# A change to a kernel

A Trainium2 kernel in Tile. Each change is traced through the code before it is run; then its result is given, and at the end why.

## The inputs

From the reference program:

~~~python
D_MODEL = 1024
BATCH = 1
SEQ = 1024
DEPTH = 1
CHUNK = 64
Q_BLOCK = 128
A_HEADS = 8
A_HEAD_DIM = D_MODEL // 16
A_WIDTH = A_HEADS * A_HEAD_DIM
POOL_WINDOWS = (2, 4, 8, 16)
POOL_GROUPS = len(POOL_WINDOWS)
POOL_WIDTH = D_MODEL // 4
POOL_GROUP_DIM = POOL_WIDTH // POOL_GROUPS
CONV_WIDTH = D_MODEL // 4
CONV_K = 3
N_BRANCH = 3
MIX_WIDTH = A_WIDTH + POOL_WIDTH + CONV_WIDTH
D_FF = 4 * D_MODEL
RMS_EPS = 1e-6
NEG_INF = -1e30
IN_COLS = 3 * A_WIDTH + A_HEADS + POOL_WIDTH + 3 * CONV_WIDTH + N_BRANCH * D_MODEL
kernel_name = 'hybrid_fox_pool_conv_block'
_drawn_inputs = setup_inputs
def setup_inputs(seed: int = 0) -> dict:
    key = jax.random.key(seed)
    ks = jax.random.split(key, 20)
    def nrm(k, shape, std):
        return jax.random.normal(k, shape, jnp.float32) * std
    d = D_MODEL
    branch_row_scale = jnp.concatenate([
        jnp.full((A_WIDTH,), A_WIDTH ** -0.5, jnp.float32),
        jnp.full((POOL_WIDTH,), POOL_WIDTH ** -0.5, jnp.float32),
        jnp.full((CONV_WIDTH,), CONV_WIDTH ** -0.5, jnp.float32)])
    return {
        'x': nrm(ks[0], (BATCH, SEQ, d), 1.0),
        'c': nrm(ks[1], (BATCH, d), 1.0),
        'w_ada': nrm(ks[2], (DEPTH, d, 6 * d), 0.5 * d ** -0.5),
        'b_ada': nrm(ks[3], (DEPTH, 6 * d), 0.02),
        'g_mix_pre': 1.0 + nrm(ks[4], (DEPTH, d), 0.05),
        'g_mix_post': 1.0 + nrm(ks[5], (DEPTH, d), 0.05),
        'g_ff_pre': 1.0 + nrm(ks[6], (DEPTH, d), 0.05),
        'g_ff_post': 1.0 + nrm(ks[7], (DEPTH, d), 0.05),
        'w_in': nrm(ks[8], (DEPTH, d, IN_COLS), d ** -0.5),
        'b_f': 3.0 + nrm(ks[9], (DEPTH, A_HEADS), 0.1),
        'w_pool': nrm(ks[10], (DEPTH, POOL_GROUPS, POOL_GROUP_DIM, POOL_GROUP_DIM), POOL_GROUP_DIM ** -0.5),
        'pool_scale': 1.0 + nrm(ks[11], (DEPTH, POOL_WIDTH), 0.1),
        'conv_w': nrm(ks[12], (DEPTH, CONV_K, CONV_WIDTH), CONV_K ** -0.5),
        'w_branch': nrm(ks[13], (DEPTH, MIX_WIDTH, d), 1.0) * branch_row_scale[None, :, None],
        'w_out': nrm(ks[14], (DEPTH, d, d), d ** -0.5),
        'w_ff1': nrm(ks[15], (DEPTH, d, D_FF), d ** -0.5),
        'w_ff2': nrm(ks[16], (DEPTH, D_FF, d), D_FF ** -0.5),
    }
def setup_inputs(seed=0):
    import zlib
    import numpy as np
    out = dict(_drawn_inputs(seed))
    spreads = {}
    factors = {'g_mix_post': 3.491,
     'g_ff_pre': 3.494,
     'g_ff_post': 4.117,
     'b_f': 64.0,
     'pool_scale': 3.445}
    for name, (base, spread) in spreads.items():
        noise = np.random.default_rng([zlib.crc32(name.encode()), seed]).standard_normal(out[name].shape)
        drawn = base * np.exp(spread * noise) if base else spread * noise
        out[name] = __import__('jax').numpy.asarray(drawn.astype(out[name].dtype))
    for name, factor in factors.items():
        out[name] = (out[name] * factor).astype(out[name].dtype)
    return out
~~~

## The kernel

This version passes the check below.

~~~python
from contextlib import ExitStack
import concourse.bass as bass
import concourse.tile as tile
from concourse import mybir
from concourse.masks import make_identity
from concourse._compat import with_exitstack
F32 = mybir.dt.float32
F32R = mybir.dt.float32r
BF16 = mybir.dt.bfloat16
AF = mybir.ActivationFunctionType
ALU = mybir.AluOpType
P = 128
S = 1024
D = 1024
KT = D // P
NT = S // P
NH = 8
DH = 64
HALF = 512
DFF = 4096
NF = DFF // P
EPS = 1e-6
NEG = -1e30
VA = 4 * DH + NH
VB = 4 * DH
CH = 2
C_BADA, C_GMPRE, C_GMPOST, C_GFPRE, C_GFPOST, C_PS, C_CW = 0, 48, 56, 64, 72, 80, 82
N_COLS = 88
@with_exitstack
def kernel_body(
    ctx: ExitStack,
    tc: tile.TileContext,
    x: bass.AP,
    c: bass.AP,
    w_ada: bass.AP,
    cols: bass.AP,
    b_f: bass.AP,
    w_in: bass.AP,
    w_vf: bass.AP,
    w_pool: bass.AP,
    w_branch: bass.AP,
    w_out: bass.AP,
    w_ff1: bass.AP,
    w_ff2: bass.AP,
    out: bass.AP,
):
    nc = tc.nc
    V, A, G, T = nc.vector, nc.scalar, nc.gpsimd, nc.tensor
    const = ctx.enter_context(tc.tile_pool(name="const", bufs=1))
    small = ctx.enter_context(tc.tile_pool(name="small", bufs=4))
    big = ctx.enter_context(tc.tile_pool(name="big", bufs=1))
    psum = ctx.enter_context(tc.tile_pool(name="psum", bufs=1, space=bass.MemoryType.PSUM))
    dram = ctx.enter_context(tc.tile_pool(name="dram", bufs=1, space=bass.MemoryType.DRAM))
    BUFS = {"H": 16, "B": 16, "M": 8, "raw": 2, "whi": 2, "wlo": 2, "G": 4}
    PBUFS = {"mm": 3, "s": 2, "pt": 2, "av": 1}
    uid = [0]
    def sb(tag, dtype=F32, shape=(P, 1024), name=None):
        uid[0] += 1
        return big.tile(list(shape), dtype, tag=tag, name=f"{name or tag}_{uid[0]}", bufs=BUFS[tag])
    def ps(tag, shape=(P, HALF)):
        uid[0] += 1
        return psum.tile(list(shape), F32, tag=tag, name=f"ps_{tag}_{uid[0]}", bufs=PBUFS[tag])
    def f32(ap):
        return ap.bitcast(F32)
    def split(hi, lo, src):
        A.activation(hi, src, AF.Copy)
        V.tensor_tensor(out=lo, in0=src, in1=f32(hi), op=ALU.subtract)
    def load_w(src):
        raw = sb("raw", name="wr")
        nc.sync.dma_start(raw, src)
        hi = sb("whi", F32R)
        lo = sb("wlo", F32R)
        split(hi, lo, raw)
        return hi, lo
    colt = const.tile([P, N_COLS], F32, name="colt")
    nc.sync.dma_start(colt, cols)
    cb = sb("G", name="cb")
    nc.sync.dma_start(cb, c.broadcast_to([P, D]))
    x_t = [None] * NT
    def load_x(t):
        x_t[t] = sb("B", name="x")
        nc.sync.dma_start(x_t[t], x[t])
    for t in range(4):
        load_x(t)
    ident = const.tile([P, P], F32, name="ident")
    make_identity(nc, ident)
    identb = const.tile([P, P], BF16, name="identb")
    V.tensor_copy(identb, ident)
    maskb = const.tile([P, P], BF16, name="maskb")
    G.memset(maskb, 0.0)
    G.affine_select(out=maskb, in_=maskb, compare_op=ALU.is_ge, fill=NEG, base=0,
                    pattern=[[-1, P]], channel_multiplier=1)
    misc = sb("B", name="misc")
    tri = misc[:, 0:P]
    G.memset(tri, 1.0)
    G.affine_select(out=tri, in_=tri, compare_op=ALU.is_ge, fill=0.0, base=0,
                    pattern=[[1, P]], channel_multiplier=-1)
    ones = misc[:, P:2 * P]
    G.memset(ones, 1.0)
    junk = const.tile([P, D], BF16, name="junk")
    bfb = const.tile([P, NH], F32, name="bfb")
    nc.sync.dma_start(bfb, b_f.broadcast_to([P, NH]))
    modc = const.tile([P, 48], F32, name="modc")
    am = const.tile([P, 8], F32, name="am")
    af = const.tile([P, 8], F32, name="af")
    inv = const.tile([P, 2, 16], F32, name="inv")
    for i in range(16):
        G.memset(inv[:, :, i:i + 1], float(i + 1))
    for g in range(4):
        r0 = (g % 2) * 64
        sl = inv[r0:r0 + 64, g // 2, :]
        V.tensor_scalar(sl, sl, float(2 << g), None, op0=ALU.min)
    V.reciprocal(inv, inv)
    br_d = dram.tile([KT, P, S], F32, name="br_d")
    x2_d = dram.tile([NT, P, D], F32, name="x2_d")
    nck_d = dram.tile([NH, S], F32, name="nck_d")
    gr_d = dram.tile([2, D], F32, name="gr_d")
    sg = sb("G", name="sgc")
    A.activation(sg, cb, AF.Sigmoid)
    V.tensor_tensor(out=cb, in0=cb, in1=sg, op=ALU.mult)
    def ada(i, tag):
        w = sb(tag, name="wa")
        nc.sync.dma_start(w, w_ada[i])
        V.tensor_tensor_reduce(out=junk, in0=w, in1=cb, scale=1.0, scalar=colt[:, C_BADA + i:C_BADA + i + 1],
                               op0=ALU.mult, op1=ALU.add, accum_out=modc[:, i:i + 1])
    def rstd(ssq, r):
        n = ssq.shape[-1]
        v = small.tile([P, n], F32, tag="rv", name="rv")
        u = small.tile([P, n], F32, tag="ru", name="ru")
        V.tensor_scalar(v, ssq, 1.0 / D, EPS, op0=ALU.mult, op1=ALU.add)
        A.activation(u, v, AF.Sqrt)
        V.reciprocal(r, u)
        V.tensor_tensor(out=u, in0=v, in1=r, op=ALU.mult)
        V.tensor_tensor(out=u, in0=u, in1=r, op=ALU.mult)
        V.tensor_scalar(u, u, -0.5, 1.5, op0=ALU.mult, op1=ALU.add)
        V.tensor_tensor(out=r, in0=r, in1=u, op=ALU.mult)
    ssq = const.tile([P, NT], F32, name="ssq")
    rs0 = const.tile([P, NT], F32, name="rs0")
    hT = [[sb("H", F32R, name=f"hT{k}{i}") for i in range(2)] for k in range(KT)]
    wv = [None] * KT
    fl = const.tile([P, NT, NH], F32, name="fl")
    vS = [None] * NT
    def norm_half(hf):
        for t in range(4 * hf, 4 * hf + 4):
            A.activation(junk, x_t[t], AF.Square, accum_out=ssq[:, t:t + 1])
        sl = slice(4 * hf, 4 * hf + 4)
        rstd(ssq[:, sl], rs0[:, sl])
        for t in range(4 * hf, 4 * hf + 4):
            if hf == 0:
                V.tensor_scalar(x_t[t], x_t[t], rs0[:, t:t + 1], None, op0=ALU.mult)
            else:
                G.tensor_scalar(x_t[t], x_t[t], rs0[:, t:t + 1], 0.0, op0=ALU.mult, op1=ALU.add)
    def hT_half(hf, k):
        p = ps("pt")
        for i in range(4):
            T.transpose(p[:, i * P:(i + 1) * P], x_t[4 * hf + i][:, k * P:(k + 1) * P], ident)
        h = sb("G", name="h32", shape=(P, HALF))
        A.activation(h, p, AF.Identity, bias=modc[:, k:k + 1], scale=am[:, k:k + 1])
        cs = slice(hf * HALF, (hf + 1) * HALF)
        split(hT[k][0][:, cs], hT[k][1][:, cs], h)
    def v_chains(hf):
        ts_ = range(4 * hf, 4 * hf + 4)
        tags = {0: ["mm", "mm", "mm", "s"], 1: ["s", "av", "mm", "mm"]}
        for part in range(2):
            c0, n = (0, VA) if part == 0 else (VA, VB)
            for t in ts_:
                p = ps(tags[part][t % 4])
                tk = slice(t * P, (t + 1) * P)
                for k in range(KT):
                    wh, wl = wv[k][:, 0, c0:c0 + n], wv[k][:, 1, c0:c0 + n]
                    hh, hl = hT[k][0][:, tk], hT[k][1][:, tk]
                    T.matmul(p[:, :n], hh, wh, start=(k == 0), stop=False)
                    T.matmul(p[:, :n], hh, wl, start=False, stop=False)
                    T.matmul(p[:, :n], hl, wh, start=False, stop=(k == KT - 1))
                if part == 0:
                    vS[t] = sb("B", F32R, (P, NH, 2, DH), name="vS")
                    V.tensor_tensor(out=fl[:, t, :], in0=p[:, VB:VA], in1=bfb, op=ALU.add)
                hs = slice(4 * part, 4 * part + 4)
                pv = p[:, 0:VB].rearrange("p (h d) -> p h d", h=4)
                A.activation(vS[t][:, hs, 0, :], pv, AF.Copy)
                V.tensor_tensor(out=vS[t][:, hs, 1, :], in0=pv, in1=f32(vS[t][:, hs, 0, :]), op=ALU.subtract)
    norm_half(0)
    for k in range(KT):
        ada(8 + k, "B")
        ada(k, "B")
        V.scalar_tensor_tensor(out=am[:, k:k + 1], in0=modc[:, 8 + k:9 + k], scalar=1.0,
                               in1=colt[:, C_GMPRE + k:C_GMPRE + k + 1], op0=ALU.add, op1=ALU.mult)
        raw = sb("raw", name="wvr", shape=(P, VA + VB))
        nc.sync.dma_start(raw, w_vf[k])
        wv[k] = sb("M", F32R, (P, 2, VA + VB), name="wv")
        split(wv[k][:, 0, :], wv[k][:, 1, :], raw)
        hT_half(0, k)
    for t in range(4, 8):
        load_x(t)
    v_chains(0)
    norm_half(1)
    for k in range(KT):
        hT_half(1, k)
    v_chains(1)
    NFL = NT * NH
    flat = fl.rearrange("p t h -> p (t h)")
    e1, s1, s2, q1, lff, pre_f = (misc[:, 256 + i * NFL:256 + (i + 1) * NFL] for i in range(6))
    ncr = misc[:, 640:640 + P]
    V.tensor_scalar(s1, flat, -1.0, None, op0=ALU.mult)
    V.tensor_tensor(out=s1, in0=s1, in1=flat, op=ALU.min)
    A.activation(e1, s1, AF.Exp)
    V.tensor_scalar(s1, e1, 2.0, None, op0=ALU.add)
    V.reciprocal(s1, s1)
    V.tensor_tensor(out=s1, in0=s1, in1=e1, op=ALU.mult)
    V.tensor_tensor(out=s2, in0=s1, in1=s1, op=ALU.mult)
    V.tensor_scalar(q1, s2, 2.0 / 17, 2.0 / 15, op0=ALU.mult, op1=ALU.add)
    for d in (13, 11, 9, 7, 5, 3, 1):
        V.tensor_tensor(out=q1, in0=q1, in1=s2, op=ALU.mult)
        V.tensor_scalar(q1, q1, 2.0 / d, None, op0=ALU.add)
    V.tensor_tensor(out=q1, in0=q1, in1=s1, op=ALU.mult)
    lf = lff.rearrange("p (t h) -> p t h", h=NH)
    V.tensor_scalar(lff, flat, 0.0, None, op0=ALU.min)
    V.tensor_tensor(out=lff, in0=lff, in1=q1, op=ALU.subtract)
    pre = pre_f.rearrange("p (t h) -> p t h", h=NH)
    V.memset(pre[:, 0, :], 0.0)
    for t in range(1, NT):
        V.tensor_tensor(out=pre[:, t, :], in0=pre[:, t - 1, :], in1=lf[:, t - 1, :], op=ALU.add)
    pc = ps("av")
    T.matmul(pc[:, :NFL], tri, lff, start=True, stop=False)
    T.matmul(pc[:, :NFL], ones, pre_f, start=False, stop=True)
    cum = const.tile([P, NT, NH], F32, name="cum")
    V.tensor_copy(cum.rearrange("p t h -> p (t h)"), pc[:, :NFL])
    pr = ps("pt")
    T.transpose(pr[:NFL, :P], cum.rearrange("p t h -> p (t h)"), ident)
    V.tensor_scalar(ncr[:NFL], pr[:NFL, :P], -1.0, None, op0=ALU.mult)
    nc.sync.dma_start(nck_d.rearrange("h (t k) -> t h k", k=P), ncr[:NFL, :])
    def gemm_T(wts, rhs, ks, hf, tag):
        p = ps(tag)
        cs = slice(hf * HALF, (hf + 1) * HALF)
        wh, wl = wts
        n = len(ks)
        for i, (kw, kr) in enumerate(ks):
            a, b = wh[:, kw * P:(kw + 1) * P], wl[:, kw * P:(kw + 1) * P]
            r0, r1 = rhs[kr][0][:, cs], rhs[kr][1][:, cs]
            T.matmul(p, a, r0, start=(i == 0), stop=False)
            T.matmul(p, a, r1, start=False, stop=False)
            T.matmul(p, b, r0, start=False, stop=(i == n - 1))
        return p
    K8 = [(k, k) for k in range(KT)]
    def proj(m, evac):
        wts = load_w(w_in[m])
        for hf in range(2):
            evac(gemm_T(wts, hT, K8, hf, "mm"), hf, slice(hf * HALF, (hf + 1) * HALF))
    A0, B0 = slice(0, 64), slice(64, 128)
    def qk_pair(p):
        QS = [sb("M", F32R, name="qs") for _ in range(2)]
        KH = [sb("M", F32R, name="kh") for _ in range(2)]
        KL = sb("M", F32R, name="kl")
        def ev_q(pp, hf, cs):
            for h, (own, oth) in enumerate(((A0, B0), (B0, A0))):
                A.activation(QS[h][own, cs], pp[own], AF.Copy, scale=0.125)
                V.scalar_tensor_tensor(out=QS[h][oth, cs], in0=pp[own], scalar=0.125,
                                       in1=f32(QS[h][own, cs]), op0=ALU.mult, op1=ALU.subtract)
        def ev_k(pp, hf, cs):
            for h, (own, oth) in enumerate(((A0, B0), (B0, A0))):
                A.activation(KH[h][own, cs], pp[own], AF.Copy)
                A.activation(KH[h][oth, cs], pp[own], AF.Copy)
                V.tensor_tensor(out=KL[own, cs], in0=pp[own], in1=f32(KH[h][own, cs]), op=ALU.subtract)
        proj(2 * p, ev_q)
        proj(2 * p + 1, ev_k)
        return QS, KH, KL
    def attention(p, QS, KH, KL):
        att = sb("M", name="att")
        for h in range(2):
            hd = 2 * p + h
            own = (A0, B0)[h]
            nck = sb("M", name="nck")
            nc.sync.dma_start(nck, nck_d[hd:hd + 1, :].broadcast_to([P, S]))
            for cq in range(4):
                Pt = []
                for i in (2 * cq, 2 * cq + 1):
                    L = (i + 1) * P
                    pr_ = sb("B", name="prob")
                    if i % 2 == 0:
                        G.memset(pr_[:, L:L + P], 0.0)
                    mx = small.tile([P, 1], F32, tag="mx", name="mx")
                    qs = slice(i * P, (i + 1) * P)
                    npc = (L + HALF - 1) // HALF
                    for pc_ in range(npc):
                        c0 = pc_ * HALF
                        n = min(HALF, L - c0)
                        nn = max(n, 256)
                        s = ps("s")
                        last = pc_ == npc - 1
                        T.matmul(s[:, :nn], QS[h][:, qs], KH[h][:, c0:c0 + nn], start=True, stop=False)
                        T.matmul(s[:, :nn], QS[h][own, qs], KL[own, c0:c0 + nn], start=False, stop=not last)
                        if last:
                            T.matmul(s[:, n - P:n], identb, maskb, start=False, stop=True)
                        V.tensor_tensor_reduce(out=pr_[:, c0:c0 + n], in0=s[:, :n], in1=nck[:, c0:c0 + n],
                                               scale=1.0, scalar=(-3e38 if pc_ == 0 else mx),
                                               op0=ALU.add, op1=ALU.max, accum_out=mx)
                    cq_ = cum[:, i, hd:hd + 1]
                    V.tensor_tensor(out=mx, in0=mx, in1=cq_, op=ALU.add)
                    V.tensor_tensor(out=mx, in0=cq_, in1=mx, op=ALU.subtract)
                    sm = small.tile([P, 1], F32, tag="sm", name="sm")
                    A.activation(pr_[:, :L], pr_[:, :L], AF.Exp, bias=mx, scale=1.0, accum_out=sm)
                    V.reciprocal(sm, sm)
                    G.tensor_scalar(pr_[:, :L], pr_[:, :L], sm, 0.0, op0=ALU.mult, op1=ALU.add)
                    Pt.append(pr_)
                av = ps("av")
                nj = 2 * cq + 2
                for j0 in range(0, nj, 2):
                    pt = ps("pt")
                    for jj in range(2):
                        for qq in range(2):
                            o = jj * 256 + qq * P
                            T.transpose(pt[:, o:o + P], Pt[qq][:, (j0 + jj) * P:(j0 + jj + 1) * P], ident)
                    PT = sb("B", F32R, (P, 2, HALF), name="PT")
                    split(PT[:, 0, :], PT[:, 1, :], pt)
                    for jj in range(2):
                        j = j0 + jj
                        st = vS[j][:, hd, :, :].rearrange("p a d -> p (a d)")
                        for pp in range(2):
                            T.matmul(av[:, :256], st, PT[:, pp, jj * 256:(jj + 1) * 256],
                                     start=(j == 0 and pp == 0), stop=(j == nj - 1 and pp == 1))
                tmp = small.tile([64, 256], F32, tag="t256", name="avt", bufs=1)
                A.activation(tmp, av[B0, :256], AF.Copy)
                V.tensor_tensor(out=att[own, cq * 256:(cq + 1) * 256], in0=av[A0, :256], in1=tmp, op=ALU.add)
        nc.sync.dma_start(br_d[p], att)
    def pool_unit(m):
        u, sA, sB = sb("G", name="pu"), sb("G", name="psa"), sb("G", name="psb")
        def ev(pp, hf, cs):
            A.activation(u[:, cs], pp, AF.Copy)
        proj(8 + m, ev)
        src, cur = u, sA
        sums = {}
        for g in range(2 * m + 2):
            w = 1 << g
            V.tensor_copy(cur[:, 0:w], src[:, 0:w])
            V.tensor_tensor(out=cur[:, w:], in0=src[:, w:], in1=src[:, :S - w], op=ALU.add)
            sums[g] = cur
            src, cur = cur, (sB if cur is sA else sA)
        pm = sums[2 * m]
        for r in range(2):
            g = 2 * m + r
            rows = slice(r * 64, r * 64 + 64)
            sm_, o_ = sums[g][rows], pm[rows]
            V.tensor_tensor(out=o_[:, 0:16], in0=sm_[:, 0:16], in1=inv[rows, m, :], op=ALU.mult)
            V.tensor_tensor(out=o_[:, 0:16], in0=o_[:, 0:16], in1=u[rows, 0:16], op=ALU.subtract)
            V.scalar_tensor_tensor(out=o_[:, 16:], in0=sm_[:, 16:], scalar=1.0 / (2 << g),
                                   in1=u[rows, 16:], op0=ALU.mult, op1=ALU.subtract)
        wp = sb("raw", name="wp", shape=(P, DH))
        nc.sync.dma_start(wp, w_pool[2 * m:2 * m + 2].rearrange("g c d -> (g c) d"))
        wpb = sb("whi", name="wpb", shape=(P, P))
        G.memset(wpb, 0.0)
        for r in range(2):
            rows = slice(r * 64, r * 64 + 64)
            V.tensor_copy(wpb[rows, rows], wp[rows, :])
        o = sb("G", name="po")
        for hf in range(2):
            cs = slice(hf * HALF, (hf + 1) * HALF)
            pp = ps("mm")
            T.matmul(pp, wpb, pm[:, cs], start=True, stop=True)
            A.activation(o[:, cs], pp, AF.Copy, scale=colt[:, C_PS + m:C_PS + m + 1])
        nc.sync.dma_start(br_d[4 + m], o)
    def conv_unit(m):
        u = sb("G", name="cu")
        y = sb("G", name="cy")
        def ev_h(pp, hf, cs):
            A.activation(u[:, cs], pp, AF.Copy)
        def ev_c(pp, hf, cs):
            V.tensor_tensor(out=u[:, cs], in0=pp, in1=u[:, cs], op=ALU.mult)
        def ev_b(pp, hf, cs):
            if hf == 0:
                cw = [colt[:, C_CW + 3 * m + j:C_CW + 3 * m + j + 1] for j in range(3)]
                V.tensor_scalar(y, u, cw[2], None, op0=ALU.mult)
                for d in (1, 2):
                    V.scalar_tensor_tensor(out=y[:, d:], in0=u[:, :S - d], scalar=cw[2 - d], in1=y[:, d:],
                                           op0=ALU.mult, op1=ALU.add)
            V.tensor_tensor(out=y[:, cs], in0=pp, in1=y[:, cs], op=ALU.mult)
        proj(10 + 3 * m, ev_h)
        proj(11 + 3 * m, ev_c)
        proj(12 + 3 * m, ev_b)
        nc.sync.dma_start(br_d[6 + m], y)
    def gate(j, b):
        sg_ = sb("G", name="sig")
        def ev(pp, hf, cs):
            A.activation(sg_[:, cs], pp, AF.Sigmoid)
        proj(16 + 3 * j + b, ev)
        return sg_
    ada_rest = list(range(16, 48))
    def more_ada(n):
        for _ in range(n):
            if ada_rest:
                ada(ada_rest.pop(0), "raw")
    qk = qk_pair(0)
    attention(0, *qk)
    pool_unit(0)
    more_ada(4)
    pool_unit(1)
    more_ada(4)
    qk = qk_pair(1)
    attention(1, *qk)
    conv_unit(0)
    more_ada(8)
    qk = qk_pair(2)
    attention(2, *qk)
    conv_unit(1)
    more_ada(8)
    qk = qk_pair(3)
    attention(3, *qk)
    more_ada(8)
    for k in range(KT):
        V.scalar_tensor_tensor(out=af[:, k:k + 1], in0=modc[:, 32 + k:33 + k], scalar=1.0,
                               in1=colt[:, C_GFPRE + k:C_GFPRE + k + 1], op0=ALU.add, op1=ALU.mult)
    for i, (g0, c0) in enumerate(((16, C_GMPOST), (40, C_GFPOST))):
        gc = const.tile([P, 8], F32, name=f"gc{i}")
        V.tensor_tensor(out=gc, in0=modc[:, g0:g0 + 8], in1=colt[:, c0:c0 + 8], op=ALU.mult)
        pg = ps("pt")
        T.transpose(pg[:8, :P], gc, ident)
        gr = sb("G", shape=(8, P), name="gr")
        V.tensor_copy(gr, pg[:8, :P])
        nc.sync.dma_start(gr_d[i:i + 1, :].rearrange("o (j p) -> (o j) p", p=P), gr)
    br = [None] * KT
    def load_br(k):
        raw = sb("raw", name="brr")
        nc.sync.dma_start(raw, br_d[k])
        hi, lo = sb("B", F32R, name="brh"), sb("B", F32R, name="brl")
        split(hi, lo, raw)
        br[k] = (hi, lo)
    mg = []
    KB = {0: [(k, k) for k in range(4)], 1: [(4, 4), (5, 5)], 2: [(6, 6), (7, 7)]}
    for j in range(KT):
        sig = {b: gate(j, b) for b in (1, 2, 0)}
        if j == 0:
            for k in (4, 5, 6, 7, 0, 1, 2, 3):
                load_br(k)
        wts = load_w(w_branch[j])
        m = sb("M", name="mg")
        tmp = sb("G", name="mt")
        for hf in range(2):
            cs = slice(hf * HALF, (hf + 1) * HALF)
            pp = gemm_T(wts, br, KB[1], hf, "s")
            V.tensor_tensor(out=m[:, cs], in0=pp, in1=sig[1][:, cs], op=ALU.mult)
            pp = gemm_T(wts, br, KB[2], hf, "pt")
            V.tensor_tensor(out=tmp[:, cs], in0=pp, in1=sig[2][:, cs], op=ALU.mult)
            V.tensor_tensor(out=m[:, cs], in0=m[:, cs], in1=tmp[:, cs], op=ALU.add)
            pp = gemm_T(wts, br, KB[0], hf, "s")
            V.tensor_tensor(out=tmp[:, cs], in0=pp, in1=sig[0][:, cs], op=ALU.mult)
            V.tensor_tensor(out=m[:, cs], in0=m[:, cs], in1=tmp[:, cs], op=ALU.add)
        mg.append(m)
    wo = []
    for k in range(KT):
        raw = sb("raw", name="wor")
        nc.sync.dma_start(raw, w_out[k])
        hi, lo = sb("H", F32R, name="woh"), sb("H", F32R, name="wol")
        split(hi, lo, raw)
        wo.append((hi, lo))
    gmb = sb("G", name="gmb")
    nc.sync.dma_start(gmb, gr_d[0:1, :].broadcast_to([P, D]))
    ssy = const.tile([P, NT, 2], F32, name="ssy")
    ssy1 = const.tile([P, NT], F32, name="ssy1")
    rsy = const.tile([P, NT], F32, name="rsy")
    ss2 = const.tile([P, NT], F32, name="ss2")
    rs2 = const.tile([P, NT], F32, name="rs2")
    h2T = [None] * KT
    for tp in range(4):
        xs = []
        for t in (2 * tp, 2 * tp + 1):
            tk = slice(t * P, (t + 1) * P)
            xt = sb("raw" if tp % 2 == 0 else "G", name="x2")
            nc.sync.dma_start(xt, x[t])
            mh = sb("whi", F32R, (P, KT, P), name="mh")
            ml = sb("wlo", F32R, (P, KT, P), name="ml")
            for k in range(KT):
                split(mh[:, k, :], ml[:, k, :], mg[k][:, tk])
            pss = []
            for n in range(2):
                p = ps("mm" if t % 2 == 0 else "s")
                ns = slice(n * HALF, (n + 1) * HALF)
                for k in range(KT):
                    T.matmul(p, mh[:, k, :], wo[k][0][:, ns], start=(k == 0), stop=False)
                    T.matmul(p, mh[:, k, :], wo[k][1][:, ns], start=False, stop=False)
                    T.matmul(p, ml[:, k, :], wo[k][0][:, ns], start=False, stop=(k == KT - 1))
                A.activation(junk[:, ns], p, AF.Square, accum_out=ssy[:, t, n:n + 1])
                pss.append(p)
            V.tensor_tensor(out=ssy1[:, t:t + 1], in0=ssy[:, t, 0:1], in1=ssy[:, t, 1:2], op=ALU.add)
            rstd(ssy1[:, t:t + 1], rsy[:, t:t + 1])
            for n in range(2):
                ns = slice(n * HALF, (n + 1) * HALF)
                y = sb("G", shape=(P, HALF), name="yt")
                V.scalar_tensor_tensor(out=y, in0=pss[n], scalar=rsy[:, t:t + 1], in1=gmb[:, ns],
                                       op0=ALU.mult, op1=ALU.mult)
                V.tensor_tensor(out=xt[:, ns], in0=xt[:, ns], in1=y, op=ALU.add)
            nc.sync.dma_start(x2_d[t], xt)
            A.activation(junk, xt, AF.Square, accum_out=ss2[:, t:t + 1])
            rstd(ss2[:, t:t + 1], rs2[:, t:t + 1])
            V.tensor_scalar(xt, xt, rs2[:, t:t + 1], None, op0=ALU.mult)
            xs.append(xt)
        for k0 in range(0, KT, 2):
            p = ps("pt")
            for kk in range(2):
                for i in range(2):
                    o = kk * 256 + i * P
                    T.transpose(p[:, o:o + P], xs[i][:, (k0 + kk) * P:(k0 + kk + 1) * P], ident)
            for kk in range(2):
                k = k0 + kk
                if h2T[k] is None:
                    h2T[k] = (sb("B", F32R, name="h2h"), sb("B", F32R, name="h2l"))
                h = small.tile([P, 256], F32, tag="t256", name="h2t", bufs=1)
                A.activation(h, p[:, kk * 256:(kk + 1) * 256], AF.Identity,
                             bias=modc[:, 24 + k:25 + k], scale=af[:, k:k + 1])
                cs = slice(tp * 256, (tp + 1) * 256)
                V.tensor_copy(h2T[k][0][:, cs], h)
                V.tensor_tensor(out=h2T[k][1][:, cs], in0=h, in1=f32(h2T[k][0][:, cs]), op=ALU.subtract)
    yacc = [None] * NT
    gfb = sb("G", name="gfb")
    nc.sync.dma_start(gfb, gr_d[1:2, :].broadcast_to([P, D]))
    ssf = const.tile([P, NT, 2], F32, name="ssf")
    ssf1 = const.tile([P, NT], F32, name="ssf1")
    rsf = const.tile([P, NT], F32, name="rsf")
    nch = NF // CH
    for ch in range(nch):
        us, w2 = [], []
        for f in range(ch * CH, (ch + 1) * CH):
            wts = load_w(w_ff1[f])
            uh, ul = sb("H", F32R, name="uh"), sb("H", F32R, name="ul")
            rr = sb("G", name="fr")
            for hf in range(2):
                cs = slice(hf * HALF, (hf + 1) * HALF)
                p = gemm_T(wts, h2T, K8, hf, "mm")
                r = rr[:, cs]
                A.activation(r, p, AF.Relu)
                V.tensor_tensor(out=r, in0=r, in1=r, op=ALU.mult)
                split(uh[:, cs], ul[:, cs], r)
            us.append((uh, ul))
            raw = sb("raw", name="w2r")
            nc.sync.dma_start(raw, w_ff2[f])
            hi, lo = sb("H", F32R, name="w2h"), sb("H", F32R, name="w2l")
            split(hi, lo, raw)
            w2.append((hi, lo))
        last = ch == nch - 1
        for t in range(NT):
            tk = slice(t * P, (t + 1) * P)
            if ch == 0:
                yacc[t] = sb("M", name="yacc")
            for n in range(2):
                ns = slice(n * HALF, (n + 1) * HALF)
                p = ps(("s", "s", "av")[(2 * t + n) % 3])
                for i in range(CH):
                    T.matmul(p, us[i][0][:, tk], w2[i][0][:, ns], start=(i == 0), stop=False)
                    T.matmul(p, us[i][0][:, tk], w2[i][1][:, ns], start=False, stop=False)
                    T.matmul(p, us[i][1][:, tk], w2[i][0][:, ns], start=False, stop=(i == CH - 1))
                if ch == 0:
                    A.activation(yacc[t][:, ns], p, AF.Copy)
                else:
                    V.tensor_tensor(out=yacc[t][:, ns], in0=yacc[t][:, ns], in1=p, op=ALU.add)
                if last:
                    A.activation(junk[:, ns], yacc[t][:, ns], AF.Square, accum_out=ssf[:, t, n:n + 1])
            if last:
                xt = sb("G", name="x2r")
                nc.sync.dma_start(xt, x2_d[t])
                V.tensor_tensor(out=ssf1[:, t:t + 1], in0=ssf[:, t, 0:1], in1=ssf[:, t, 1:2], op=ALU.add)
                rstd(ssf1[:, t:t + 1], rsf[:, t:t + 1])
                for n in range(2):
                    ns = slice(n * HALF, (n + 1) * HALF)
                    ya = yacc[t][:, ns]
                    V.scalar_tensor_tensor(out=ya, in0=ya, scalar=rsf[:, t:t + 1], in1=gfb[:, ns],
                                           op0=ALU.mult, op1=ALU.mult)
                    V.tensor_tensor(out=ya, in0=ya, in1=xt[:, ns], op=ALU.add)
                    nc.sync.dma_start(out[0, tk, ns], ya)
_INS = ["x", "c", "w_ada", "cols", "b_f", "w_in", "w_vf", "w_pool", "w_branch", "w_out", "w_ff1", "w_ff2"]
_OUTS = [((1, 1024, 1024), "float32")]
def _layout(np, inp):
    a = {k: np.asarray(v) for k, v in inp.items()}
    def colv(v, n):
        return v.reshape(n, P).T
    def mtile(w, c0):
        return w.reshape(-1, P, w.shape[-1])[:, :, c0:c0 + P].transpose(1, 0, 2).reshape(P, -1)
    w_in = a["w_in"][0]
    starts = []
    for p in range(4):
        starts += [p * P, 512 + p * P]
    starts += [1544, 1544 + P]
    for m in range(2):
        starts += [1800 + m * P, 2312 + m * P, 2056 + m * P]
    for j in range(KT):
        starts += [2568 + b * 1024 + j * P for b in (0, 1, 2)]
    wr = w_in.reshape(KT, P, -1)
    cols = [colv(a["b_ada"][0], 48), colv(a["g_mix_pre"][0], 8), colv(a["g_mix_post"][0], 8),
            colv(a["g_ff_pre"][0], 8), colv(a["g_ff_post"][0], 8), colv(a["pool_scale"][0], 2),
            a["conv_w"][0].reshape(3, 2, P).transpose(2, 1, 0).reshape(P, 6)]
    return {
        "x": a["x"].reshape(NT, P, D),
        "c": a["c"],
        "w_ada": a["w_ada"][0].reshape(D, 48, P).transpose(1, 2, 0),
        "cols": np.concatenate(cols, axis=1),
        "b_f": a["b_f"],
        "w_in": np.stack([mtile(w_in, s) for s in starts]),
        "w_vf": np.concatenate([wr[:, :, 1024:1280], wr[:, :, 1536:1544], wr[:, :, 1280:1536]], axis=2),
        "w_pool": a["w_pool"][0],
        "w_branch": np.stack([mtile(a["w_branch"][0], j * P) for j in range(KT)]),
        "w_out": a["w_out"][0].reshape(KT, P, D),
        "w_ff1": np.stack([mtile(a["w_ff1"][0], f * P) for f in range(NF)]),
        "w_ff2": a["w_ff2"][0].reshape(NF, P, D),
    }
def kernel(**inputs):
    import numpy as _np
    import concourse.bacc as _bacc
    import concourse.tile as _tile
    from concourse import mybir as _mybir
    from concourse.bass_utils import run_bass_kernel_spmd as _run
    nc = _bacc.Bacc("TRN2", target_bir_lowering=False, num_devices=1)
    laid = _layout(_np, inputs)
    arrays, args = {}, []
    for name in _INS:
        a = _np.ascontiguousarray(laid[name])
        arrays[f"in_{name}_dram"] = a
        args.append(nc.dram_tensor(f"in_{name}_dram", a.shape, _mybir.dt.from_np(a.dtype), kind="ExternalInput").ap())
    for i, (shape, dtype) in enumerate(_OUTS):
        dt = _mybir.dt.from_np(_np.dtype(dtype))
        args.append(nc.dram_tensor(f"out_{i}_dram", shape, dt, kind="ExternalOutput").ap())
    with _tile.TileContext(nc) as tc:
        kernel_body(tc, *args)
    r = _run(nc, [arrays], core_ids=[0])
    return r.results[0]["out_0_dram"]
~~~

## The check

Each version is built for the chip and then run in the instruction-level simulator with its race detector on. The run must end, and the outputs must be finite and agree with the reference within bounds. A version can fail by a data race, a semaphore race, a deadlock, NaN or inf, wrong values, a read of memory that it has not written, or a refusal by the build. The simulator fills memory that was never written with NaN and refuses most reads of bytes that still belong to an earlier tile. Tile gives a tile its slot at its first write; tiles of one tag take their slots in the order in which the code first writes them, while other ready work may be reordered; a deadlock over slots is found when the kernel is built.

## Change 1, to the kernel above

~~~diff
--- before.py
+++ after.py
@@ -36,7 +36,8 @@
     cols: bass.AP,
     b_f: bass.AP,
     w_in: bass.AP,
-    w_vf: bass.AP,
+    w_va: bass.AP,
+    w_vb: bass.AP,
     w_pool: bass.AP,
     w_branch: bass.AP,
     w_out: bass.AP,
@@ -72,34 +73,34 @@
         lo = sb("wlo", F32R)
         split(hi, lo, raw)
         return hi, lo
-    colt = const.tile([P, N_COLS], F32, name="colt")
-    nc.sync.dma_start(colt, cols)
-    cb = sb("G", name="cb")
-    nc.sync.dma_start(cb, c.broadcast_to([P, D]))
+    ccol = const.tile([P, KT], F32, name="ccol")
+    nc.sync.dma_start(ccol, c)
     x_t = [None] * NT
     def load_x(t):
         x_t[t] = sb("B", name="x")
         nc.sync.dma_start(x_t[t], x[t])
     for t in range(4):
         load_x(t)
+    colt = const.tile([P, N_COLS], F32, name="colt")
+    nc.sync.dma_start(colt, cols)
+    bfb = const.tile([P, NH], F32, name="bfb")
+    nc.sync.dma_start(bfb, b_f.broadcast_to([P, NH]))
     ident = const.tile([P, P], F32, name="ident")
     make_identity(nc, ident)
+    misc = sb("B", name="misc")
+    ones = misc[:, 0:P]
+    V.memset(ones, 1.0)
+    tri = misc[:, P:2 * P]
+    G.memset(tri, 1.0)
+    G.affine_select(out=tri, in_=tri, compare_op=ALU.is_ge, fill=0.0, base=0,
+                    pattern=[[1, P]], channel_multiplier=-1)
     identb = const.tile([P, P], BF16, name="identb")
-    V.tensor_copy(identb, ident)
+    G.tensor_copy(identb, ident)
     maskb = const.tile([P, P], BF16, name="maskb")
     G.memset(maskb, 0.0)
     G.affine_select(out=maskb, in_=maskb, compare_op=ALU.is_ge, fill=NEG, base=0,
                     pattern=[[-1, P]], channel_multiplier=1)
-    misc = sb("B", name="misc")
-    tri = misc[:, 0:P]
-    G.memset(tri, 1.0)
-    G.affine_select(out=tri, in_=tri, compare_op=ALU.is_ge, fill=0.0, base=0,
-                    pattern=[[1, P]], channel_multiplier=-1)
-    ones = misc[:, P:2 * P]
-    G.memset(ones, 1.0)
     junk = const.tile([P, D], BF16, name="junk")
-    bfb = const.tile([P, NH], F32, name="bfb")
-    nc.sync.dma_start(bfb, b_f.broadcast_to([P, NH]))
     modc = const.tile([P, 48], F32, name="modc")
     am = const.tile([P, 8], F32, name="am")
     af = const.tile([P, 8], F32, name="af")
@@ -109,15 +110,25 @@
     for g in range(4):
         r0 = (g % 2) * 64
         sl = inv[r0:r0 + 64, g // 2, :]
-        V.tensor_scalar(sl, sl, float(2 << g), None, op0=ALU.min)
+        G.tensor_scalar(sl, sl, float(2 << g), None, op0=ALU.min)
     V.reciprocal(inv, inv)
+    sc = const.tile([P, KT], F32, name="sc")
+    A.activation(sc, ccol, AF.Exp, scale=-1.0)
+    V.tensor_scalar(sc, sc, 1.0, None, op0=ALU.add)
+    V.reciprocal(sc, sc)
+    V.tensor_tensor(out=sc, in0=sc, in1=ccol, op=ALU.mult)
+    cdg = sb("G", name="cdg")
+    cb = sb("G", name="cb")
+    for k in range(KT):
+        V.tensor_scalar(cdg[:, k * P:(k + 1) * P], ident, sc[:, k:k + 1], None, op0=ALU.mult)
+    for n in range(2):
+        pcb = ps("pt")
+        T.matmul(pcb, ones, cdg[:, n * HALF:(n + 1) * HALF], start=True, stop=True)
+        V.tensor_copy(cb[:, n * HALF:(n + 1) * HALF], pcb)
     br_d = dram.tile([KT, P, S], F32, name="br_d")
     x2_d = dram.tile([NT, P, D], F32, name="x2_d")
     nck_d = dram.tile([NH, S], F32, name="nck_d")
     gr_d = dram.tile([2, D], F32, name="gr_d")
-    sg = sb("G", name="sgc")
-    A.activation(sg, cb, AF.Sigmoid)
-    V.tensor_tensor(out=cb, in0=cb, in1=sg, op=ALU.mult)
     def ada(i, tag):
         w = sb(tag, name="wa")
         nc.sync.dma_start(w, w_ada[i])
@@ -128,8 +139,8 @@
         v = small.tile([P, n], F32, tag="rv", name="rv")
         u = small.tile([P, n], F32, tag="ru", name="ru")
         V.tensor_scalar(v, ssq, 1.0 / D, EPS, op0=ALU.mult, op1=ALU.add)
-        A.activation(u, v, AF.Sqrt)
-        V.reciprocal(r, u)
+        A.activation(u, v, AF.Ln)
+        A.activation(r, u, AF.Exp, scale=-0.5)
         V.tensor_tensor(out=u, in0=v, in1=r, op=ALU.mult)
         V.tensor_tensor(out=u, in0=u, in1=r, op=ALU.mult)
         V.tensor_scalar(u, u, -0.5, 1.5, op0=ALU.mult, op1=ALU.add)
@@ -137,7 +148,8 @@
     ssq = const.tile([P, NT], F32, name="ssq")
     rs0 = const.tile([P, NT], F32, name="rs0")
     hT = [[sb("H", F32R, name=f"hT{k}{i}") for i in range(2)] for k in range(KT)]
-    wv = [None] * KT
+    wvA = [None] * 4
+    wvB = [None] * 4
     fl = const.tile([P, NT, NH], F32, name="fl")
     vS = [None] * NT
     def norm_half(hf):
@@ -158,45 +170,78 @@
         A.activation(h, p, AF.Identity, bias=modc[:, k:k + 1], scale=am[:, k:k + 1])
         cs = slice(hf * HALF, (hf + 1) * HALF)
         split(hT[k][0][:, cs], hT[k][1][:, cs], h)
-    def v_chains(hf):
-        ts_ = range(4 * hf, 4 * hf + 4)
-        tags = {0: ["mm", "mm", "mm", "s"], 1: ["s", "av", "mm", "mm"]}
-        for part in range(2):
-            c0, n = (0, VA) if part == 0 else (VA, VB)
-            for t in ts_:
-                p = ps(tags[part][t % 4])
-                tk = slice(t * P, (t + 1) * P)
-                for k in range(KT):
-                    wh, wl = wv[k][:, 0, c0:c0 + n], wv[k][:, 1, c0:c0 + n]
-                    hh, hl = hT[k][0][:, tk], hT[k][1][:, tk]
-                    T.matmul(p[:, :n], hh, wh, start=(k == 0), stop=False)
-                    T.matmul(p[:, :n], hh, wl, start=False, stop=False)
-                    T.matmul(p[:, :n], hl, wh, start=False, stop=(k == KT - 1))
-                if part == 0:
-                    vS[t] = sb("B", F32R, (P, NH, 2, DH), name="vS")
-                    V.tensor_tensor(out=fl[:, t, :], in0=p[:, VB:VA], in1=bfb, op=ALU.add)
-                hs = slice(4 * part, 4 * part + 4)
-                pv = p[:, 0:VB].rearrange("p (h d) -> p h d", h=4)
-                A.activation(vS[t][:, hs, 0, :], pv, AF.Copy)
-                V.tensor_tensor(out=vS[t][:, hs, 1, :], in0=pv, in1=f32(vS[t][:, hs, 0, :]), op=ALU.subtract)
+    def v_chain(t, part, tag):
+        n = VA if part == 0 else VB
+        p = ps(tag)
+        tk = slice(t * P, (t + 1) * P)
+        for k in range(KT):
+            w = (wvA, wvB)[part][k // 2]
+            wh, wl = w[:, k % 2, 0, :], w[:, k % 2, 1, :]
+            hh, hl = hT[k][0][:, tk], hT[k][1][:, tk]
+            T.matmul(p[:, :n], hh, wh, start=(k == 0), stop=False)
+            T.matmul(p[:, :n], hh, wl, start=False, stop=False)
+            T.matmul(p[:, :n], hl, wh, start=False, stop=(k == KT - 1))
+        if part == 0:
+            vS[t] = sb("B", F32R, (P, NH, 2, DH), name="vS")
+            V.tensor_tensor(out=fl[:, t, :], in0=p[:, VB:VA], in1=bfb, op=ALU.add)
+        hs = slice(4 * part, 4 * part + 4)
+        pv = p[:, 0:VB].rearrange("p (h d) -> p h d", h=4)
+        A.activation(vS[t][:, hs, 0, :], pv, AF.Copy)
+        V.tensor_tensor(out=vS[t][:, hs, 1, :], in0=pv, in1=f32(vS[t][:, hs, 0, :]), op=ALU.subtract)
+    def pool_split(hi, lo, src):
+        G.tensor_scalar(hi, src, 1.0, 0.0, op0=ALU.mult, op1=ALU.add)
+        G.tensor_tensor(out=lo, in0=src, in1=f32(hi), op=ALU.subtract)
     norm_half(0)
+    pu, uw = [None] * 2, [None] * 2
     for k in range(KT):
         ada(8 + k, "B")
         ada(k, "B")
         V.scalar_tensor_tensor(out=am[:, k:k + 1], in0=modc[:, 8 + k:9 + k], scalar=1.0,
                                in1=colt[:, C_GMPRE + k:C_GMPRE + k + 1], op0=ALU.add, op1=ALU.mult)
-        raw = sb("raw", name="wvr", shape=(P, VA + VB))
-        nc.sync.dma_start(raw, w_vf[k])
-        wv[k] = sb("M", F32R, (P, 2, VA + VB), name="wv")
-        split(wv[k][:, 0, :], wv[k][:, 1, :], raw)
+        if k % 2 == 0:
+            wvA[k // 2] = sb("M", F32R, (P, 2, 2, VA), name="wva")
+        raw = sb("raw", name="wvr", shape=(P, VA))
+        nc.sync.dma_start(raw, w_va[k])
+        pool_split(wvA[k // 2][:, k % 2, 0, :], wvA[k // 2][:, k % 2, 1, :], raw)
         hT_half(0, k)
+        if k < 2:
+            uw[k] = load_w(w_in[8 + k])
+            pu[k] = sb("G", name="pu")
+    for k2 in range(4):
+        raw = sb("raw", name="wvr", shape=(P, 2, VB))
+        nc.sync.dma_start(raw, w_vb[k2])
+        wvB[k2] = sb("M", F32R, (P, 2, 2, VB), name="wvb")
+        pool_split(wvB[k2][:, :, 0, :], wvB[k2][:, :, 1, :], raw)
     for t in range(4, 8):
         load_x(t)
-    v_chains(0)
+    def gemm_T(wts, rhs, ks, hf, tag):
+        p = ps(tag)
+        cs = slice(hf * HALF, (hf + 1) * HALF)
+        wh, wl = wts
+        n = len(ks)
+        for i, (kw, kr) in enumerate(ks):
+            a, b = wh[:, kw * P:(kw + 1) * P], wl[:, kw * P:(kw + 1) * P]
+            r0, r1 = rhs[kr][0][:, cs], rhs[kr][1][:, cs]
+            T.matmul(p, a, r0, start=(i == 0), stop=False)
+            T.matmul(p, a, r1, start=False, stop=False)
+            T.matmul(p, b, r0, start=False, stop=(i == n - 1))
+        return p
+    K8 = [(k, k) for k in range(KT)]
+    for t, tag in zip(range(4), ("mm", "mm", "mm", "s")):
+        v_chain(t, 0, tag)
+    for m, tag in zip(range(2), ("s", "av")):
+        A.activation(pu[m][:, 0:HALF], gemm_T(uw[m], hT, K8, 0, tag), AF.Copy)
+    for t, tag in zip(range(4), ("mm", "mm", "mm", "s")):
+        v_chain(t, 1, tag)
     norm_half(1)
     for k in range(KT):
         hT_half(1, k)
-    v_chains(1)
+    for t, tag in zip(range(4, 8), ("mm", "mm", "mm", "s")):
+        v_chain(t, 0, tag)
+    for m, tag in zip(range(2), ("s", "av")):
+        A.activation(pu[m][:, HALF:S], gemm_T(uw[m], hT, K8, 1, tag), AF.Copy)
+    for t, tag in zip(range(4, 8), ("mm", "mm", "mm", "s")):
+        v_chain(t, 1, tag)
     NFL = NT * NH
     flat = fl.rearrange("p t h -> p (t h)")
     e1, s1, s2, q1, lff, pre_f = (misc[:, 256 + i * NFL:256 + (i + 1) * NFL] for i in range(6))
@@ -229,19 +274,6 @@
     T.transpose(pr[:NFL, :P], cum.rearrange("p t h -> p (t h)"), ident)
     V.tensor_scalar(ncr[:NFL], pr[:NFL, :P], -1.0, None, op0=ALU.mult)
     nc.sync.dma_start(nck_d.rearrange("h (t k) -> t h k", k=P), ncr[:NFL, :])
-    def gemm_T(wts, rhs, ks, hf, tag):
-        p = ps(tag)
-        cs = slice(hf * HALF, (hf + 1) * HALF)
-        wh, wl = wts
-        n = len(ks)
-        for i, (kw, kr) in enumerate(ks):
-            a, b = wh[:, kw * P:(kw + 1) * P], wl[:, kw * P:(kw + 1) * P]
-            r0, r1 = rhs[kr][0][:, cs], rhs[kr][1][:, cs]
-            T.matmul(p, a, r0, start=(i == 0), stop=False)
-            T.matmul(p, a, r1, start=False, stop=False)
-            T.matmul(p, b, r0, start=False, stop=(i == n - 1))
-        return p
-    K8 = [(k, k) for k in range(KT)]
     def proj(m, evac):
         wts = load_w(w_in[m])
         for hf in range(2):
@@ -265,11 +297,11 @@
         proj(2 * p + 1, ev_k)
         return QS, KH, KL
     def attention(p, QS, KH, KL):
-        att = sb("M", name="att")
+        att = sb("B", name="att")
         for h in range(2):
             hd = 2 * p + h
             own = (A0, B0)[h]
-            nck = sb("M", name="nck")
+            nck = sb("B", name="nck")
             nc.sync.dma_start(nck, nck_d[hd:hd + 1, :].broadcast_to([P, S]))
             for cq in range(4):
                 Pt = []
@@ -323,10 +355,7 @@
                 V.tensor_tensor(out=att[own, cq * 256:(cq + 1) * 256], in0=av[A0, :256], in1=tmp, op=ALU.add)
         nc.sync.dma_start(br_d[p], att)
     def pool_unit(m):
-        u, sA, sB = sb("G", name="pu"), sb("G", name="psa"), sb("G", name="psb")
-        def ev(pp, hf, cs):
-            A.activation(u[:, cs], pp, AF.Copy)
-        proj(8 + m, ev)
+        u, sA, sB = pu[m], sb("G", name="psa"), sb("G", name="psb")
         src, cur = u, sA
         sums = {}
         for g in range(2 * m + 2):
@@ -389,22 +418,16 @@
             if ada_rest:
                 ada(ada_rest.pop(0), "raw")
     qk = qk_pair(0)
-    attention(0, *qk)
-    pool_unit(0)
-    more_ada(4)
-    pool_unit(1)
-    more_ada(4)
-    qk = qk_pair(1)
-    attention(1, *qk)
-    conv_unit(0)
-    more_ada(8)
-    qk = qk_pair(2)
-    attention(2, *qk)
-    conv_unit(1)
-    more_ada(8)
-    qk = qk_pair(3)
-    attention(3, *qk)
-    more_ada(8)
+    for p in range(4):
+        attention(p, *qk)
+        if p < 3:
+            qk = qk_pair(p + 1)
+        if p < 2:
+            pool_unit(p)
+        if p == 3:
+            conv_unit(0)
+            conv_unit(1)
+        more_ada(12)
     for k in range(KT):
         V.scalar_tensor_tensor(out=af[:, k:k + 1], in0=modc[:, 32 + k:33 + k], scalar=1.0,
                                in1=colt[:, C_GFPRE + k:C_GFPRE + k + 1], op0=ALU.add, op1=ALU.mult)
@@ -564,7 +587,7 @@
                                            op0=ALU.mult, op1=ALU.mult)
                     V.tensor_tensor(out=ya, in0=ya, in1=xt[:, ns], op=ALU.add)
                     nc.sync.dma_start(out[0, tk, ns], ya)
-_INS = ["x", "c", "w_ada", "cols", "b_f", "w_in", "w_vf", "w_pool", "w_branch", "w_out", "w_ff1", "w_ff2"]
+_INS = ["x", "c", "w_ada", "cols", "b_f", "w_in", "w_va", "w_vb", "w_pool", "w_branch", "w_out", "w_ff1", "w_ff2"]
 _OUTS = [((1, 1024, 1024), "float32")]
 def _layout(np, inp):
     a = {k: np.asarray(v) for k, v in inp.items()}
@@ -587,12 +610,13 @@
             a["conv_w"][0].reshape(3, 2, P).transpose(2, 1, 0).reshape(P, 6)]
     return {
         "x": a["x"].reshape(NT, P, D),
-        "c": a["c"],
+        "c": a["c"].reshape(KT, P).T,
         "w_ada": a["w_ada"][0].reshape(D, 48, P).transpose(1, 2, 0),
         "cols": np.concatenate(cols, axis=1),
         "b_f": a["b_f"],
         "w_in": np.stack([mtile(w_in, s) for s in starts]),
-        "w_vf": np.concatenate([wr[:, :, 1024:1280], wr[:, :, 1536:1544], wr[:, :, 1280:1536]], axis=2),
+        "w_va": np.concatenate([wr[:, :, 1024:1280], wr[:, :, 1536:1544]], axis=2),
+        "w_vb": wr[:, :, 1280:1536].reshape(4, 2, P, VB).transpose(0, 2, 1, 3),
         "w_pool": a["w_pool"][0],
         "w_branch": np.stack([mtile(a["w_branch"][0], j * P) for j in range(KT)]),
         "w_out": a["w_out"][0].reshape(KT, P, D),
~~~

### Trace

1. The diff, hunk by hunk.
- Signature, `_INS`, `_layout`: `w_vf` becomes `w_va` and `w_vb`; `c` becomes a [128, 8] column layout.
- Start: `ccol` replaces the broadcast load of `cb`; constants are reordered; `ones` and `tri` swap columns of `misc`; some ops move to GpSimd.
- `cb` is rebuilt from `sc`, `cdg` and `ones` through tag `pt`; `cdg` and `cb` take tag G. `sg` goes.
- `rstd`: Ln and Exp replace Sqrt and reciprocal.
- `wvA`/`wvB`: eight M tiles. `v_chain` is one chain. `pool_split` is on GpSimd.
- `uw[k] = load_w(w_in[8 + k])` and `pu[k] = sb("G", name="pu")` are hoisted ahead of attention; `gemm_T` moves up.
- `att` and `nck` move from M to B.
- `pool_unit` uses `pu[m]`; the main sequence becomes a loop with `more_ada(12)`.

2. Layout. `a["c"].reshape(KT, P).T` puts channel k·128+p at [p, k]. `cdg[:, k*P:(k+1)*P]` is `ident` times `sc[:, k]`, a diagonal; with `ones` as lhsT each output row is the column sum, so `cb[*, k*128+p] = sc[p, k]`. `sc` is c/(1+exp(-c)), the same silu. `ones` is written by `V.memset` on columns 0:128 before the matmul, and `ident` by `make_identity`. `w_vb` is (8,128,256) → (4,2,128,256) → (4,128,2,256), matching `raw` of shape (P, 2, VB). `w_va` rows are 264 wide, matching VA. These close.

3. `rstd`: Ln of v, then Exp with scale -0.5, gives v^-0.5, and the Newton lines follow unchanged. v is positive through EPS. `u` is overwritten by `V.tensor_tensor(out=u, in0=v, in1=r...)` only after Exp has read it; Tile tracks that. Closed.

4. Operands. `pool_split` reads `raw` and writes `wvA`/`wvB`, all SBUF, so the rule in the Trainium skill's PSUM page that GpSimd cannot touch PSUM is kept. `G.tensor_copy(identb, ident)` and the `G.tensor_scalar(sl, ...)` minimum are in SBUF too. The Trainium skill does not say more about float32r output from GpSimd; the value subtracted is what was stored, so the split is consistent.

5. Tags M and B. M: `wvA[0..3]` and `wvB[0..3]` fill 8 slots; `qk_pair(0)` takes 5 once the v chains end. `qk_pair(p+1)` comes after `attention(p)`, so its tiles can wait for the old five. An M slot grows from 4160 to 4224 bytes, 512 bytes over eight, which is small. B during attention: 8 `vS`, `att`, `nck` (up to 2), two or more `prob`, `PT`, within 16. Closed.

6. Tags whi and wlo, 2 slots each. `uw[0]` and `uw[1]` hold both until the second-half chains `gemm_T(uw[m], hT, K8, 1, tag)`. Between them no other `load_w` is written; `pool_split` uses M. The next is `qk_pair(0)`, which waits for their release. Closed.

7. Tag G, 4 slots. Do the hoisted `pu` tiles leave room? First writes in order: `cdg`, `cb`, eight `h32` for half 0, `pu[0]`, `pu[1]` (at `A.activation(pu[m][:, 0:HALF], ...)`), eight `h32` for half 1, then `pool_unit(0)`.
- `cdg` is released after the two `pcb` matmuls.
- `cb` is read by every `ada`, up to ada(47). The list of 32 is consumed 12 at p=0, 12 at p=1, 8 at p=2.
- During the second `h32` run, `cb`, `pu[0]`, `pu[1]` are live and one slot serves `h32`. That moves on.

8. `pool_unit(0)`, at p=0. Live: `cb`, `pu[0]`, `pu[1]`: three of four. The loop `for g in range(2 * m + 2)` has two trips with m=0. Trip g=0 writes `sA`, taking the fourth slot. Trip g=1 does `V.tensor_copy(cur[:, 0:w], src[:, 0:w])` with `cur = sB`, `src = sA`: a fifth tile. Which of the four can be released first?
- `sA` is read by this very step, and is `pm`, read by the later matmul.
- `pu[0]` is `u`, read after this loop in `in1=u[rows, 0:16]` and `in1=u[rows, 16:]`.
- `pu[1]` is read last in `pool_unit(1)`, whose first instructions write its own `sA`, a G tile written after this `sB` in tag order. It cannot come ahead.
- `cb` goes only after ada(47).

In the earlier version the live set here was `cb`, `u`, `sA`, `sB`, exactly four, and the second `pu` did not exist yet.

9. Can the remaining `ada` calls run ahead and free `cb`, as ready work may be reordered? ada(16..27) need only `raw` tiles, so they can. ada(28..47) come after `qk_pair(2)` and `pool_unit(1)` in the `raw` order.
- `wpb` of `pool_unit(0)` takes one whi slot, and is released only after `T.matmul(pp, wpb, pm[:, cs], ...)`, which needs `pm` and hence `sB`.
- That matmul is also the first write of an `mm` tile, so the later `mm` tiles of `qk_pair(2)` stay behind it in order.
- `load_w(w_in[4])` takes the other whi slot, and its matmuls wait for `mm`, so it keeps it. `load_w(w_in[5])` loads a `raw` slot and cannot split.
- The other `raw` slot goes to `wp` of `pool_unit(1)`, whose copy into `wpb` needs a whi slot behind that of `w_in[5]`. Both `raw` slots are then held.
- ada(28) has no `raw` slot, so `cb` is never released. The circle is `sB` → `cb` → ada(28) → `raw` → whi → `wpb` matmul → `sB`.

10. The remaining places. `conv_unit` at p=3 uses `u`, `y` in G after all `ada` are done, so it would fit. `ada_rest` is empty before `af` is built, so `modc` is complete. Indices 10+3m in `w_in` are unchanged. No read of unwritten bytes appears in `pu`: both halves are filled before `pool_unit`.

11. Weighing. The value path, layouts and engine operands check out. The one fault is the G tag: five tiles (`cb`, `pu[0]`, `pu[1]`, `sA`, `sB`) must live together in four slots, and the only possible escape through early `ada` work is shut by tag order on `raw`, whi and `mm`. It does not depend on the schedule. The forecast is a deadlock over slots found when the kernel is built.

Verdict before the run: it deadlocks (chance of passing: 3 in 100).

### Result

The version deadlocked.

~~~text
DeadlockException: Deadlock detected!
Tile psb_258_1876 (needed by I-1879, InstTensorCopy from kernel.py::363) is waiting for a slot of tag 'G' of pool 'big' (bufs=4); all of that tag's slots are held by cb_7_131, psa_257_1875, pu_35_213, pu_44_240.
Tile whi_378_2534 (needed by I-2536, InstActivation from kernel.py::67) is waiting for a slot of tag 'whi' of pool 'big' (bufs=2); all of that tag's slots are held by whi_373_2470, wpb_260_1889.
Tile wa_389_2630 (needed by I-2631, InstDMACopy from kernel.py::134) is waiting for a slot of tag 'raw' of pool 'big' (bufs=2); all of that tag's slots are held by wp_384_2616, wr_377_2532.
If the tiles on a line above must be live at the same time, raise bufs= for their tag or give some of them another tag.
  line 642, in kernel: with _tile.TileContext(nc) as tc:
~~~

## Trying a fix

Steps 7 to 9 found this fault. The message's first line shows `psb_258` waiting for tag G, bufs=4, held by `cb_7`, `psa_257`, `pu_35` and `pu_44`; its whi and raw lines are step 9's circle. A repair must seat `psa` and `psb` outside G; M has three slots beside the five of `qk_pair`.

~~~diff
--- before.py
+++ after.py
@@ -356,5 +356,5 @@
         nc.sync.dma_start(br_d[p], att)
     def pool_unit(m):
-        u, sA, sB = pu[m], sb("G", name="psa"), sb("G", name="psb")
+        u, sA, sB = pu[m], sb("M", name="psa"), sb("M", name="psb")
         src, cur = u, sA
         sums = {}
~~~

When `po` is written `pu[0]` has been read for the last time, so G then holds `cb`, `pu[1]` and `po`, three of four. M holds five tiles of `qk_pair(p + 1)` plus two, seven of eight, and the older five are released by `attention(p)`, which comes earlier. No slot grows, so the space total stays. The remaining risk is a hidden second fault, such as the minimum on `inv[64:128]` moved to GpSimd after a full-height memset, or the new `rstd` values. Chance of passing: 85 in 100.

The patched version passed the check.

The run confirms that the patch cures the slot fault; the patched version was not run on a chip. The cause's "must seat `psa` and `psb` outside G" is too strong: by count, moving one would do, since `pu[0]` is read for the last time before `po` is written, though no run tried that alone. Given up is room in M: until `pool_unit(0)` is done, its two tiles hold two of the three slots that `qk_pair(2)` could have taken early, and `pool_unit(1)` does the same to `qk_pair(3)`.

## Why change 1 failed

The rule is that tiles live at once in a tag need as many slots, unless one can be released without the tile that waits. The message names the waiting tile and the four holders in G, and its whi and raw lines show two links of the closed way out; why no holder can be released, and the remaining links, come from the code. In the kernel before the change each `pu` was first written in its own `pool_unit`, so `cb`, `pu`, `psa` and `psb` fitted four slots.

On a chip. The build stops while the instructions are being ordered, so no program exists and nothing reaches a chip.

The trace in hindsight. The forecast was right. Step 8 decided it by counting the live G tiles against four slots, and step 9 showed why early `ada` work cannot free `cb`; both hold. The split of the 32 `ada` calls into 12, 12 and 8, and the growth of an M slot from 4160 to 4224 bytes, stand when recounted. Step 7's open question about room in G is settled by the result. The build stopped before the value path of steps 2 and 3 could be tested; the patched version, which keeps those lines, passed the check.

To carry over. When a change hoists the first write of a tile ahead of its old place, recount the live tiles of its tag at every later first write, including long-lived ones such as `cb`, and follow whether any holder can be released without the waiting tile.
